# A change to a kernel

A Trainium2 kernel in raw Bass. Each change is traced through the code before it is run; then its result is given, and at the end why.

## The inputs

From the reference program:

~~~python
D_MODEL = 1024
BATCH = 1
SEQ = 512
DEPTH = 2
GRID_W = 64
NA_HEADS = 8
NA_HEAD_DIM = 64
NA_WIN_ROWS = 8
NA_WIN_COLS = 16
MLA_HEADS = 8
MLA_Q_RANK = 256
MLA_KV_RANK = 128
MLA_NOPE_DIM = 64
MLA_ROPE_DIM = 32
MLA_V_DIM = 64
ROPE_THETA = 10000.0
D_FF = 4 * D_MODEL
Q_BLOCK = 128
NORM_EPS = 1e-6
NA_WIDTH = NA_HEADS * NA_HEAD_DIM
MLA_WIDTH = MLA_HEADS * MLA_V_DIM
IN_SIZES = (NA_WIDTH, NA_WIDTH, NA_WIDTH, MLA_Q_RANK, MLA_KV_RANK, MLA_ROPE_DIM, 2 * D_MODEL)
IN_COLS = sum(IN_SIZES)
RPB_ROWS = 2 * NA_WIN_ROWS - 1
RPB_COLS = 2 * NA_WIN_COLS - 1
DEPTH_2 = 1
HEAD_DIM = 64
MIX_WIDTH = D_MODEL
GROUP_WIDTH = MIX_WIDTH // 4
CONV_WIDTH = 3
POOL_WINDOWS = (2, 4, 8, 16)
POOL_GROUP = GROUP_WIDTH // len(POOL_WINDOWS)
DSA_HEADS = GROUP_WIDTH // HEAD_DIM
IDX_HEADS = 8
IDX_DIM = 64
DSA_TOPK_MAX = 256
MOBA_HEADS = GROUP_WIDTH // HEAD_DIM
MOBA_BLOCK = 256
MOBA_TOPB_MAX = 3
REL_BUCKETS = 32
REL_MAX_DIST = 128
N_ATTN_HEADS = DSA_HEADS + MOBA_HEADS
def setup_inputs(seed=0):
    out = dict(first_inputs(seed))
    for name, value in second_inputs(seed + 1).items():
        if name != "x":
            out[name + "_2"] = value
    return out
def setup_inputs(seed=0):
    import zlib
    import numpy as np
    out = dict(_drawn_inputs(seed))
    spreads = {}
    factors = {'b_gate': 8.0,
     'rpb': 7.759,
     'g_q': 8.0,
     'g_kv': 3.471,
     'pool_scale_2': 3.005,
     'g_ple_2': 23.337}
    for name, (base, spread) in spreads.items():
        noise = np.random.default_rng([zlib.crc32(name.encode()), seed]).standard_normal(out[name].shape)
        drawn = base * np.exp(spread * noise) if base else spread * noise
        out[name] = __import__('jax').numpy.asarray(drawn.astype(out[name].dtype))
    for name, factor in factors.items():
        out[name] = (out[name] * factor).astype(out[name].dtype)
    return out
~~~

## The kernel

This version passes the check below. Parts that the changes do not touch are left out, as marked.

~~~python
from collections import Counter
from contextlib import ExitStack, contextmanager
import numpy as np
import concourse.bass as bass
from concourse import mybir
F32 = mybir.dt.float32
F32R = mybir.dt.float32r
I32 = mybir.dt.int32
ALU = mybir.AluOpType
ACT = mybir.ActivationFunctionType
AX = mybir.AxisListType
P = 128
D = 1024
S = 512
KT = D // P
TT = S // P
DEPTH = 2
CH = 2048
NEG = -1.0e30
TAKEN = -3.0e38
EPS = 1e-6
ROWS, COLS = 8, 64
NAH = MLAH = 8
HD = 64
C_Q, C_K, C_V, C_CQ, C_CKV, C_UQ, C_UKV = 0, 2, 4, 6, 7, 8, 9
# ... lines 26 to 32 stand in the diff
ADA_LAY = 4
V_GMIX, V_GMLP, V_BG, V_GQ, V_GKV, NV1 = 0, 8, 16, 32, 34, 35
W_GF, W_PRE, W_PS, W_CW, W_MPOST, W_FPRE, W_FPOST, W_PLE, NV2 = 0, 8, 16, 18, 24, 32, 40, 48, 56
M_SHA, M_SCA, M_GA, M_SHM, M_SCM, M_GM = (NV1 + 8 * i for i in range(6))
class View:
    def __init__(self, eng, made, per, entered):
        self.eng, self.made, self.per, self.entered = eng, made, per, entered
# ... lines 40 to 51 left out
    def next(self, name, k=1, unit=1):
        self.n[name] += k * unit
        return self.value(name, self.n[name])
    def count(self, name, k):
        return self.value(name, self.n[name] + k)
    def skip(self, name, k=1):
        self.n[name] += k
    def own(self, name):
        return self.value(name, self.p[name])
    def tick(self, name, unit=1):
        frame = 0 if self.l is None else 3 if self.last else 2 if self.j is not None else 1
        self.made[name][frame] += unit
        self.p[name] += unit
        return unit
# ... lines 66 to 83 left out
        for name, (_, _, ff) in self.per.items():
# ... lines 85 to 93 left out
def build(nc, per, a, out):
    made = {n: [0, 0, 0, 0] for n in SIGNALS}
    with ExitStack() as ctx:
# ... lines 97 to 105 left out
        lin_full = sem("lin_full")
        lin_out = sem("lin_out")
# ... lines 108 to 111 left out
        hi_ready = sem("hi_ready")
        act_ready = sem("act_ready")
# ... lines 114 to 130 left out
        small2_in = sem("small2_in")
# ... lines 132 to 134 left out
        ix_full = sem("ix_full")
        ix_relu = sem("ix_relu")
        ix_used = sem("ix_used")
        ya_ready = sem("ya_ready")
        pool_d = sem("pool_d")
# ... lines 140 to 144 left out
        sems = dict(osplit_ready=osplit_ready, act_ready=act_ready, o_copied=o_copied)
# ... lines 146 to 168 left out
        act_hi = fixed("act_hi", [KT, S], F32R)
        act_lo = fixed("act_lo", [KT, S], F32R)
# ... lines 171 to 180 left out
        cur = fixed("cur", [NV1 + 48])
        scl = fixed("scl", [2, KT])
        vec1 = fixed("vec1", [DEPTH, NV1])
        vec2 = fixed("vec2", [NV2])
# ... lines 185 to 192 left out
        iw = fixed("iw", [TT, 8])
# ... lines 194 to 199 left out
        def at(name, kb, shape, dt=F32):
            off = arena0 + int(kb * 1024)
            assert off + 4 * int(np.prod(shape)) <= arena_end, (name, kb, arena0, arena_end)
            return nc.alloc_sbuf_tensor_at(name, [P] + shape, dt, offset=off)
# ... lines 204 to 243 left out
        zc = at("zc", 0, [8, S])
        zq = at("zq", 16, [8, S])
        iq = at("iq", 32, [4, S])
        ik = at("ik", 40, [S])
        V2 = at("V2", 42, [TT, S])
        wide = at("wide", 50, [8, S])
        selm = at("selm", 66, [1152])
        ixr = at("ixr", 70.5, [2, S])
        p2_sb = at("p2_sb", 0, [4, S])
        pt2_sb = at("pt2_sb", 8, [2, S])
        s2_sb = at("s2_sb", 12, [2, S])
        relT = at("relT", 16, [8])
# ... lines 256 to 262 stand in the diff
        h2_hi = at("h2_hi", 0, [H2T, S], F32R)
        h2_lo = at("h2_lo", 44, [H2T, S], F32R)
        fraw = nc.alloc_sbuf_tensor_at("fraw", [P, KT, S], F32, offset=nc.sbuf_base + (-nc.sbuf_base) % 64 + 16384)
        pin = at("pin", 0, [TT, 256])
        pT = at("pT", 4, [2, S])
        pT_hi = at("pT_hi", 8, [2, S], F32R)
        pT_lo = at("pT_lo", 12, [2, S], F32R)
        pg = at("pg", 16, [KT, S])
        outb = at("outb", 32, [TT, D])
        ps = ctx.enter_context(nc.psum_tensor("ps", [P, 8, 512], F32))
        B_S, B_T, B_O, B_N = 2, 4, 6, 7
# ... lines 274 to 295 left out
        for h in [4, 5, 6, 7, 0, 1, 2, 3]:
            r0 = 64 * (h % 2)
            zt = (0 if h < 4 else 4) + (h % 4) // 2
            for q in range(TT):
                n = P * (q + 1)
                s0 = (0, 0, 256, 640)[q]
# ... lines 302 to 312 left out
        def _(sp):
# ... lines 314 to 317 left out
            for dst, src in ((ident, "ident"), (ones, "ones"), (namask, "namask"), (vec1, "vec1"),
                             (vec2, "vec2"), (modf, "bada"), (cT, "cT"), (invf, "invf")):
                sp.dma_start(dst if dst is modf else dst[:], a[src]).then_inc(consts_in, v.tick("consts_in", 16))
# ... lines 321 to 336 left out
        def _(pool):
# ... lines 338 to 343 left out
        def _(act):
            v = View(act, made, per, mlp_entered)
            sc = nc.scalar
            def split_hi(c):
                k = c % 2
                if v.l is None:
                    n = 16 * (c // 2 + 1)
                else:
                    if v.last and c >= C2_END:
                        return
                    n = v.l * (8 * C_LAYER) + 16 * (c // 2 + 1)
                    if v.j is not None:
                        n = n + v.j * 64
                act.wait_ge(raw_landed[k], n)
                sc.activation(whi[:, k, :], raw[:, k, :], ACT.Copy).then_inc(w_hi, 1)
            def evac(i, dst, func=ACT.Copy, rows=slice(0, P), cols=S, **kw):
                act.wait_ge(lin_full, v.next("lin_full"))
                sc.activation(dst, ps[rows, i % 2, 0:cols], func, **kw).then_inc(lin_out, v.tick("lin_out"))
                act.wait_ge(lin_out, v.own("lin_out"))
                v.skip("lin_out")
            def square(t, src):
                if t >= 2:
                    act.wait_ge(sum_step, v.next("sum_step"))
                sc.activation(sq[:, t % 2, :], src, ACT.Square).then_inc(sq_ready, v.tick("sq_ready"))
                if t == KT - 1:
                    act.wait_ge(sum_step, v.next("sum_step", 2))
            def norm(n_tiles, dim, src=None, hi=None, shift=None):
                for t in range(n_tiles if src else 0):
                    if t >= 2:
                        act.wait_ge(sq_used, v.next("sq_used"))
                    sc.activation(sq[:, t % 2, :], src(t), ACT.Square).then_inc(sq_ready, v.tick("sq_ready"))
                act.wait_ge(sq_used, v.next("sq_used", min(2, n_tiles) if src else 1))
                sc.activation(std[:], ps[:, B_N, :], ACT.Sqrt, bias=eps[:, 0:1],
                              scale=1.0 / dim).then_inc(std_ready, v.tick("std_ready"))
                act.wait_ge(std_ready, v.own("std_ready"))
                for t in range(n_tiles if hi else 0):
                    act.wait_ge(scaled_ready, v.next("scaled_ready"))
                    if shift is None:
                        ins = sc.activation(hi(t), tmp[:, t % 2, :], ACT.Copy)
                    else:
                        ins = sc.activation(hi(t), tmp[:, t % 2, :], ACT.Identity, bias=shift(t))
                    ins.then_inc(hi_ready, v.tick("hi_ready"))
            def load_ada(h):
                act.dma_start(ada2[:, h % 2, :],
                              a["w_ada"][bass.ds(v.l * (KT * ADA_LAY) + (KT * ADA_PRO + h), 1)]
                              .rearrange("o p f -> (o p) f")).then_inc(ada2_landed[h % 2], 16)
            def attend(units, p, pt, sb, n=0, ada0=None):
                for i in range(len(units) + 4):
                    if i < len(units):
                        w = units[i]["n"]
                        biased = units[i]["bias"] is not None
                        act.wait_ge(max_ready, v.count("max_ready", i + 1))
                        src = sb[:, i % 2, 0:w] if biased else ps[:, B_S + i % 2, 0:w]
                        sc.activation(p[:, i % 4, 0:w], src, ACT.Exp, bias=nmax[:, i % 4, :],
                                      scale=-1.0 if biased else 1.0,
                                      accum_out=rsum[:, i % 4, :]).then_inc(exp_done, v.tick("exp_done"))
                    u = i - 3
                    if 0 <= u < len(units):
                        w = units[u]["n"]
                        act.wait_ge(pt_full, v.count("pt_full", u + 1))
                        if u >= 2:
                            act.wait_ge(pv_done, v.count("pv_done", u - 1))
                        sc.activation(pt[:, u % 2, 0:w], ps[:, B_T + u % 2, 0:w],
                                      ACT.Copy).then_inc(pt_copied, v.tick("pt_copied"))
                    u = i - 4
                    if units is b2_units and u >= 0 and u % 8 == 7:
                        act.wait_ge(pv_done, v.count("pv_done", u + 1))
                        sc.activation(act_hi[:, (6, 7, 4, 5)[u // 8], :], ps[:, B_O, :],
                                      ACT.Copy).then_inc(o_hi, v.tick("o_hi"))
# ... lines 413 to 426 left out
            sc.activation(csig[:], cT[:], ACT.Sigmoid).then_inc(c_sig, v.tick("c_sig"))
            act.wait_ge(c_sig, v.own("c_sig"))
            act.wait_ge(ang_ready, v.next("ang_ready"))
            sc.activation(sinT[:], ang[:, 0, :], ACT.Sin)
            sc.activation(cosT[:], ang[:, 1, :], ACT.Sin).then_inc(sin_done, v.tick("sin_done"))
            act.wait_ge(sin_done, v.own("sin_done"))
            for t in range(KT):
                evac(t, x[:, t, :])
                square(t, x[:, t, :])
            for c in range(2):
# ... lines 437 to 448 stand in the diff
                        evac(n, (QT if c < C_K else KTn)[:, 2 * (c % 2) + i, :],
                             scale=HD ** -0.5 if c < C_K else 1.0)
                        n += 1
                    split_hi(c + 2)
                for c in range(C_V, C_CQ):
                    for t in range(TT):
                        evac(n, Ve[:, t, 256 * (c - C_V):256 * (c - C_V) + 256], cols=256)
                        n += 1
                    split_hi(c + 2)
# ... lines 458 to 472 left out
                for t in range(4):
                    act.wait_ge(lin_full, v.next("lin_full"))
                    b = ps[:, n % 2, :]
                    sc.activation(qT[0:64, 2 * t, :], b[0:64, :], ACT.Copy, scale=96 ** -0.5)
                    sc.activation(qT[0:64, 2 * t + 1, :], b[64:128, :], ACT.Copy,
                                           scale=96 ** -0.5).then_inc(lin_out, v.tick("lin_out"))
# ... lines 479 to 486 left out
                for t in range(4):
                    act.wait_ge(lin_full, v.next("lin_full"))
                    b = ps[:, n % 2, :]
                    sc.activation(kT[0:64, 2 * t, :], b[0:64, :], ACT.Copy)
                    sc.activation(kT[0:64, 2 * t + 1, :], b[64:128, :], ACT.Copy).then_inc(lin_out, v.tick("lin_out"))
# ... lines 492 to 501 left out
                for br in range(2):
                    for t in range(4):
                        sc.activation(os_hi[:, t, :], (o_na, o_mla)[br][:, t, :], ACT.Copy).then_inc(osplit_hi, v.tick("osplit_hi"))
# ... lines 505 to 521 left out
                for t in range(KT):
                    sc.activation(act_hi[:, t, :], merged[:, t, :], ACT.Copy).then_inc(hi_ready, v.tick("hi_ready"))
                    act.wait_ge(hi_ready, v.own("hi_ready"))
# ... lines 525 to 536 left out
                norm(KT, D, hi=lambda t: act_hi[:, t, :],
                     shift=lambda t: cur[:, M_SHM + t:M_SHM + t + 1])
                with v.ff():
                    for c in range(4):
                        for i in range(2):
                            t = 2 * c + i
                            evac(n + t, rel_u[:, t % 2, :], ACT.Relu)
                            if t:
                                act.wait_ge(square_ready, v.next("square_ready"))
                                sc.activation(hid_hi[:, t - 1, :], squ[:, (t - 1) % 2, :],
                                                       ACT.Copy).then_inc(hi_ready, v.tick("hi_ready"))
                                act.wait_ge(hi_ready, v.own("hi_ready"))
                        split_hi(C_FF + c + 2)
                    act.wait_ge(square_ready, v.next("square_ready"))
                    sc.activation(hid_hi[:, 7, :], squ[:, 1, :], ACT.Copy).then_inc(hi_ready, v.tick("hi_ready"))
                    act.wait_ge(hi_ready, v.own("hi_ready"))
                    residual(n + KT, C_FF + 4, M_GM)
            for dst, src in ((relT, "relT"), (onehot, "onehot"), (poolw, "poolw"), (pcnt, "pcnt"),
                             (caus, "caus")):
                d = dst[0:32] if dst is relT or dst is onehot else dst[:]
                act.dma_start(d, a[src]).then_inc(small2_in, v.tick("small2_in", 16))
            norm(KT, D)
            for t in range(KT):
                act.wait_ge(scaled_ready, v.next("scaled_ready"))
                sc.activation(x[:, t, :].rearrange("p (r c) -> p r c", r=ROWS),
                                       tmp[:, t % 2, :].rearrange("p (c r) -> p r c", r=ROWS),
                                       ACT.Copy).then_inc(permuted, v.tick("permuted"))
# ... lines 564 to 567 left out
            act.wait_ge(lin_full, v.next("lin_full"))
            sc.activation(relrow[0:8, P - 1:P - 1 + S], ps[0:8, 0, :], ACT.Copy).then_inc(lin_out, v.tick("lin_out"))
            act.wait_ge(lin_out, v.own("lin_out"))
            act.wait_ge(lin_out, v.next("lin_out"))
            act.dma_start(relscr[:, 0:P - 1 + S], relrow[0:8, 0:P - 1 + S]).then_inc(rel_out, v.tick("rel_out", 16))
            act.wait_ge(rel_out, v.next("rel_out", 1, 16))
            for h in range(8):
# ... lines 575 to 615 stand in the diff
                for t in range(KT):
                    act.wait_ge(x_ready, v.next("x_ready"))
                    square(t, x[:, t, :])
                norm(KT, D, hi=lambda t: act_hi[:, t, :])
            for t in range(KT):
                evac(n, mixr[:, t, :])
                n += 1
                if t % 2:
                    split_hi(C2_OUT + t // 2 + 2)
                square(t, mixr[:, t, :])
            norm(KT, D)
            added()
            for c in range(H2T):
                act.wait_ge(lin_full, v.next("lin_full"))
                sc.activation(std[:], ps[:, n % 2, :], ACT.Sigmoid)
                sc.activation(sq[:, 0, :], ps[:, n % 2, :], ACT.Copy).then_inc(lin_out, v.tick("lin_out"))
# ... lines 632 to 637 left out
                sc.activation(h2_hi[:, c, :], tmp[:, c % 2, :], ACT.Copy).then_inc(hi_ready, v.tick("hi_ready"))
                act.wait_ge(hi_ready, v.own("hi_ready"))
            for t in range(KT):
                act.wait_ge(half_used, v.next("half_used"))
                split_hi(C2_DOWN + 2 * t + 2)
                act.wait_ge(lin_full, v.next("lin_full"))
                sc.activation(fraw[:, t, :], ps[:, n % 2, :], ACT.Copy).then_inc(lin_out, v.tick("lin_out"))
# ... lines 645 to 655 left out
            for t in range(2):
                sc.activation(pT_hi[:, t, :], pT[:, t, :], ACT.Copy).then_inc(hi_ready, v.tick("hi_ready"))
                act.wait_ge(hi_ready, v.own("hi_ready"))
# ... lines 659 to 674 left out
            act.wait_ge(fin_out, v.next("fin_out", TT, 16))
        @block.vector
        def _(dve):
# ... lines 678 to 682 left out
            def low(dst, src, hi, done):
                ve.tensor_tensor(dst, src, hi.bitcast(F32), ALU.subtract).then_inc(sems[done], v.tick(done))
                dve.wait_ge(sems[done], v.own(done))
            def norm(n_tiles, src, scale, hi, lo, shift=None):
                dve.wait_ge(std_ready, v.next("std_ready"))
                chain(ve.reciprocal(rstd[:], std[:]))
                for t in range(n_tiles + 1):
                    if t < n_tiles:
                        ve.scalar_tensor_tensor(tmp[:, t % 2, :], src(t), scale(t), rstd[:],
                                                         ALU.mult, ALU.mult).then_inc(scaled_ready, v.tick("scaled_ready"))
                        dve.wait_ge(scaled_ready, v.own("scaled_ready"))
                    if t:
                        dve.wait_ge(hi_ready, v.next("hi_ready"))
                        h = hi(t - 1).bitcast(F32)
                        if shift is None:
                            ins = ve.tensor_tensor(lo(t - 1), tmp[:, (t - 1) % 2, :], h, ALU.subtract)
                        else:
                            ins = ve.scalar_tensor_tensor(lo(t - 1), tmp[:, (t - 1) % 2, :],
                                                          shift(t - 1), h, ALU.add, ALU.subtract)
                        ins.then_inc(act_ready, v.tick("act_ready"))
                        dve.wait_ge(act_ready, v.own("act_ready"))
# ... lines 704 to 724 left out
            def topk_round(m):
                t = m // 16 + 1
                s0, n = (0, 256, 640)[t - 1], P * (t + 1)
                sc = selm[:, s0:s0 + n]
                if m % 16 == 0:
                    chain(ve.tensor_tensor(sc[:, n - P:n], sc[:, n - P:n], caus[:], ALU.add))
                chain(ve.max(top8[:], sc))
                chain(ve.match_replace(sc, top8[:], sc, TAKEN))
                if m % 16 == 15:
                    chain(ve.tensor_scalar(sc, sc, TAKEN, NEG, ALU.not_equal, ALU.mult))
# ... lines 735 to 744 left out
            def modulation(summed, h):
                k = h % KT
                dve.wait_ge(ada2_landed[h % 2], v.l * (8 * KT * ADA_LAY) + 16 * (h // 2 + 1))
                if k == 0:
                    if h % (2 * KT):
                        dve.wait_ge(lin_full, v.next("lin_full"))
# ... lines 751 to 758 left out
            def attend(units, p, sb, obuf, summed=None, h0=0):
                for i in range(len(units) + 4):
                    if i < len(units):
# ... lines 762 to 765 left out
                        dve.wait_ge(s_full, v.count("s_full", i + 1))
                        src = ps[:, B_S + i % 2, 0:n]
                        if u["sel"] is not None:
                            chain(ve.tensor_tensor(sb[:, i % 2, 0:n], src, u["sel"], ALU.add))
                            src = sb[:, i % 2, 0:n]
# ... lines 771 to 781 left out
                    if 0 <= w < len(units):
                        n = units[w]["n"]
                        dve.wait_ge(exp_done, v.count("exp_done", w + 1))
                        chain(ve.reciprocal(rinv[:, w % 4, :], rsum[:, w % 4, :]))
                        ve.tensor_scalar(p[:, w % 4, 0:n], p[:, w % 4, 0:n], rinv[:, w % 4, :], None,
                                         ALU.mult).then_inc(p_ready, v.tick("p_ready"))
                    w = i - 4
                    if w >= 0 and w % 8 == 7:
                        dve.wait_ge(pv_done, v.count("pv_done", w + 1))
                        if units is b2_units:
                            dve.wait_ge(o_hi, v.next("o_hi"))
                            t = (6, 7, 4, 5)[w // 8]
                            low(act_lo[:, t, :], ps[:, B_O, :], act_hi[:, t, :], "o_copied")
                        else:
# ... lines 796 to 803 stand in the diff
                v.skip("pv_done", len(units))
            ve.memset(eps[:], EPS)
            dve.wait_ge(c_sig, v.next("c_sig"))
            ve.tensor_tensor(cact[:], cT[:], csig[:], ALU.mult).then_inc(cact_ready, 1)
            dve.wait_ge(cact_ready, 1)
            dve.wait_ge(pos_in, v.next("pos_in", 1, 16))
# ... lines 810 to 812 left out
            chain(ve.tensor_scalar(ang[:, 0, :], kk[:, 0, :], invf[:, 0:1], None, ALU.mult))
            big = 12582912.0
            chain(ve.tensor_scalar(kk[:, 0, :], ang[:, 0, :], 0.5 / np.pi, 0.0, ALU.mult, ALU.add))
# ... lines 816 to 826 left out
            ve.tensor_scalar(ang[:, 0, :], ang[:, 0, :], invf[:, 1:2], None, ALU.mult).then_inc(ang_ready, v.tick("ang_ready"))
# ... lines 828 to 830 left out
            with dve.Fori(0, ADA_PRO // 2) as i:
# ... lines 832 to 845 left out
                ve.tensor_tensor(modf[:, bass.ds(16 * i, 16)], ps[:, B_N, 0:16],
                                 modf[:, bass.ds(16 * i, 16)], ALU.add).then_inc(ada_taken, 1)
            dve.wait_ge(ada_taken, ADA_PRO // 2)
            with v.layers():
# ... lines 850 to 896 left out
                ve.scalar_tensor_tensor(scl[:, 1, :], cur[:, M_SCM:M_SCM + 8], 1.0,
                                        cur[:, V_GMLP:V_GMLP + 8], ALU.add,
                                        ALU.mult).then_inc(vec2_ready, v.tick("vec2_ready"))
                dve.wait_ge(vec2_ready, v.own("vec2_ready"))
                for br in range(2):
                    o = (o_na, o_mla)[br]
                    dve.wait_ge(lin_out, v.count("lin_out", 0))
# ... lines 904 to 919 left out
                for t in range(KT):
                    dve.wait_ge(hi_ready, v.next("hi_ready"))
                    low(act_lo[:, t, :], merged[:, t, :], act_hi[:, t, :], "act_ready")
                def residual():
                    for t in range(KT + 1):
                        if t < KT:
                            dve.wait_ge(lin_out, v.next("lin_out"))
                            ve.tensor_tensor(x[:, t, :], x[:, t, :], ybuf[:, t % 2, :],
                                             ALU.add).then_inc(x_ready, v.tick("x_ready"))
# ... lines 929 to 935 left out
                with v.ff():
                    for t in range(KT + 1):
                        if t < KT:
                            dve.wait_ge(lin_out, v.next("lin_out"))
                            ve.tensor_tensor(squ[:, t % 2, :], rel_u[:, t % 2, :],
                                                      rel_u[:, t % 2, :], ALU.mult).then_inc(square_ready, v.tick("square_ready"))
                            dve.wait_ge(square_ready, v.own("square_ready"))
                        if t:
                            dve.wait_ge(hi_ready, v.next("hi_ready"))
# ... lines 945 to 949 left out
            for t in range(KT):
                if t >= 2:
                    dve.wait_ge(permuted, v.next("permuted"))
                ve.scalar_tensor_tensor(tmp[:, t % 2, :], x[:, t, :],
                                                 vec2[:, W_GF + t:W_GF + t + 1], rstd[:],
                                                 ALU.mult, ALU.mult).then_inc(scaled_ready, v.tick("scaled_ready"))
                dve.wait_ge(scaled_ready, v.own("scaled_ready"))
            dve.wait_ge(permuted, v.next("permuted", 2))
            for t in range(KT):
                add_square(t)
            ve.memset(relrow[0:8, 0:P - 1], NEG).then_inc(rel_ready, v.tick("rel_ready"))
            dve.wait_ge(rel_ready, v.own("rel_ready"))
# ... lines 962 to 969 stand in the diff
                for k in (1, 0):
# ... lines 971 to 979 stand in the diff
                    ve.tensor_copy(dst[:, 0:d], src[:, 0:d])
                    chain(ve.tensor_tensor(dst[:, d:S], src[:, d:S], src[:, 0:S - d], ALU.add))
                    src = dst
                    wins.append(dst)
                for k, r in enumerate((slice(0, 64), slice(64, P))):
                    win = wins[2 * t + k]
                    chain(ve.tensor_tensor(win[r], win[r], pcnt[r, t, :], ALU.mult))
# ... lines 987 to 1014 stand in the diff
            for t in range(KT):
                add_square(t)
            norm_add(mixr, W_MPOST)
            norm(KT, lambda t: x[:, t, :], lambda t: vec2[:, W_FPRE + t:W_FPRE + t + 1],
                 lambda t: act_hi[:, t, :], lambda t: act_lo[:, t, :])
            for c in range(H2T):
                dve.wait_ge(lin_out, v.next("lin_out", 2))
                chain(ve.tensor_tensor(tmp[:, c % 2, :], sq[:, 0, :], std[:], ALU.mult))
                ve.tensor_tensor(tmp[:, c % 2, :], tmp[:, c % 2, :], sq[:, 1, :], ALU.mult).then_inc(prod_ready, v.tick("prod_ready"))
                dve.wait_ge(prod_ready, v.own("prod_ready"))
                dve.wait_ge(hi_ready, v.next("hi_ready"))
                low(h2_lo[:, c, :], tmp[:, c % 2, :], h2_hi[:, c, :], "act_ready")
# ... lines 1027 to 1033 left out
            for t in range(2):
                dve.wait_ge(hi_ready, v.next("hi_ready"))
                low(pT_lo[:, t, :], pT[:, t, :], pT_hi[:, t, :], "act_ready")
            v.skip("lin_out", KT)
            for t in range(KT):
                dve.wait_ge(lin_out, v.next("lin_out"))
                chain(ve.tensor_tensor(pg[:, t, :], pg[:, t, :], ybuf[:, t % 2, :], ALU.mult))
                ve.tensor_tensor(x[:, t, :], x[:, t, :], pg[:, t, :], ALU.add).then_inc(x_ready, v.tick("x_ready"))
                dve.wait_ge(x_ready, v.own("x_ready"))
        @block.tensor
        def _(pe):
            v = View(pe, made, per, mlp_entered)
            te = nc.tensor
            def bank(n):
                if v.n["lin_out"] >= 1:
                    pe.wait_ge(lin_out, v.count("lin_out", -1))
                v.skip("lin_out")
                return ps[:, n % 2, :]
            def chunk(c):
                n = v.l * C_LAYER + (c + 1)
                if v.j is not None:
                    n = n + v.j * 8
                pe.wait_ge(w_split, n)
                return whi[:, c % 2, :], wlo[:, c % 2, :]
            def three(out, w, a, start, stop, swap=False):
                (wh, wl), (ah, al) = w, a
                if swap:
                    (wh, wl), (ah, al) = a, w
# ... lines 1062 to 1068 stand in the diff
                    return three(b, (wh[:, o:o + P], wl[:, o:o + P]), src(k), k == 0, k == kts - 1)
# ... lines 1070 to 1076 stand in the diff
                                ins.then_inc(lin_full, v.tick("lin_full"))
                    return n + tiles
                for i in range(tiles):
                    b = bank(n + i)
                    for k in range(kts):
                        if i == 0 and wait is not None:
# ... lines 1083 to 1090 stand in the diff
                    for k in range(kts):
                        o = k * cols + (cols - width)
                        ah, al = src(k)
                        ins = three(b[:, 0:width], (wh[:, o:o + width], wl[:, o:o + width]),
# ... lines 1095 to 1100 stand in the diff
                    pe.wait_ge(sq_ready, v.next("sq_ready"))
                    te.matmul(ps[:, B_N, :], ones[:], sq[:, t % 2, :], start=(t == 0),
                              stop=(t == n_tiles - 1)).then_inc(sq_used, v.tick("sq_used"))
            def norm_x(steps=KT):
                pe.wait_ge(sum_step, v.next("sum_step", steps))
                v.skip("sq_ready", steps)
                te.matmul(ps[:, B_N, :], ones[:], ssum[:], start=True,
                          stop=True).then_inc(sq_used, v.tick("sq_used"))
            def attend(units, p, pt, n=0, acc=None):
                for i in range(len(units) + 4):
                    if i < len(units):
                        u = units[i]
                        if i >= 2:
                            pe.wait_ge(exp_done, v.count("exp_done", i - 1))
                        te.matmul(ps[:, B_S + i % 2, 0:u["n"]], u["q"], u["k"], start=True,
                                  stop=True).then_inc(s_full, v.tick("s_full"))
                    if acc is not None and i in (15, len(units) + 2):
# ... lines 1118 to 1123 left out
                        ins.then_inc(lin_full, v.tick("lin_full"))
                    w = i - 3
                    if 0 <= w < len(units):
                        pe.wait_ge(p_ready, v.count("p_ready", w + 1))
                        if w >= 2:
                            pe.wait_ge(pt_copied, v.count("pt_copied", w - 1))
# ... lines 1130 to 1134 left out
                    if w >= 0:
                        u = units[w]
                        if w % 8 == 0 and w:
                            pe.wait_ge(o_copied, v.count("o_copied", w // 8))
                        pe.wait_ge(pt_copied, v.count("pt_copied", w + 1))
# ... lines 1140 to 1150 left out
            pe.wait_ge(x_in, v.next("x_in", TT, 16))
            for t in range(KT):
# ... lines 1153 to 1155 left out
                ins.then_inc(lin_full, v.tick("lin_full"))
# ... lines 1157 to 1166 left out
            with v.layers():
                norm_x(0)
                n = linear(0, C_Q, 2, KT, 256, h, wait="act_ready")
# ... lines 1170 to 1173 left out
                pe.wait_ge(lin_out, v.count("lin_out", 0))
# ... lines 1175 to 1182 left out
                n = linear(n, C_UQ, 8, 2, 1024, cn, wait="act_ready")
                pe.wait_ge(act_ready, v.next("act_ready"))
# ... lines 1185 to 1187 left out
                pe.wait_ge(lin_out, v.count("lin_out", 0))
# ... lines 1189 to 1192 left out
                for br in range(2):
                    for c in range(4):
                        n = linear(n, (C_GNA, C_GMLA)[br] + c, 2, KT, 256, h)
                    for c in range(2):
                        n = linear(n, (C_BNA, C_BMLA)[br] + c, 4, 4, 512, os,
                                   wait="osplit_ready" if c == 0 else None)
# ... lines 1199 to 1208 stand in the diff
            norm_x(0)
            pe.wait_ge(small2_in, v.next("small2_in", 5, 16))
            v.skip("lin_out")
# ... lines 1212 to 1221 stand in the diff
                    o = 256 * k + P
                    ins = three(b[:, 8 * t:8 * t + 8], (wh[:, o:o + 8], wl[:, o:o + 8]),
                                (act_hi[:, k, P * t:P * t + P], act_lo[:, k, P * t:P * t + P]),
# ... lines 1225 to 1245 stand in the diff
            for c in range(4):
                n = linear(n, C2_OUT + c, 2, KT, 256, h)
            norm_x()
            norm_x()
            for c in range(H2T):
                n = linear(n, C2_GU + c, 2, KT, 256, h, wait="act_ready" if c == 0 else None)
            for t in range(KT):
                b = bank(n)
                for half in range(2):
                    wh, wl = chunk(C2_DOWN + 2 * t + half)
                    for k in range(11):
                        kk_ = 11 * half + k
                        if t == 0:
                            pe.wait_ge(act_ready, v.next("act_ready"))
# ... lines 1260 to 1263 left out
                ins.then_inc(lin_full, v.tick("lin_full"))
# ... lines 1265 to 1268 left out
            for t in range(2):
# ... lines 1270 to 1272 left out
                ins.then_inc(lin_full, v.tick("lin_full"))
                n += 1
            for c in range(4):
                n = linear(n, C2_PG + c, 2, KT, 256, h, wait="act_ready" if c == 0 else None)
            n = linear(n, C2_PP, KT, 2, 1024, lambda k: (pT_hi[:, k, :], pT_lo[:, k, :]),
                       wait="act_ready")
            pe.wait_ge(x_ready, v.next("x_ready", 3 * KT))
            for t in range(TT):
                for k in range(2):
# ... lines 1282 to 1285 left out
                    ins.then_inc(lin_full, v.tick("lin_full"))
# ... lines 1287 to 1316 left out
def chunks(w, cols):
    k, n = w.shape
    c = w.reshape(k // P, P, n // cols, cols).transpose(2, 1, 0, 3).reshape(n // cols, P, -1)
    return np.pad(c, ((0, 0), (0, 0), (0, CH - c.shape[2])))
def columns(v):
    return v.reshape(-1, P).T
def kernel(**inputs):
# ... lines 1324 to 1326 left out
    stream, vec1 = [], []
    for l in range(DEPTH):
# ... lines 1329 to 1335 left out
        stream.append(chunks(np.concatenate([
            uq[:, :, :64].reshape(256, 512), uq[:, :, 64:].reshape(256, 256),
            np.concatenate([uq[:, :, 80:], uq[:, :, 64:80]], 2).reshape(256, 256)], 1), 1024))
        ukv = i["w_ukv"][l].reshape(P, 8, 128)
        stream.append(chunks(np.concatenate([ukv[:, :, :64].reshape(P, 512),
                                             ukv[:, :, 64:].reshape(P, 512)], 1), 1024))
        for k, br in enumerate(("w_br_na", "w_br_mla")):
            stream += [chunks(w[:, 1952 + D * k:1952 + D * k + D], 256), chunks(i[br][l], 512)]
        stream.append(chunks(i["w_out"][l], 256))
        for j in range(FFJ):
            stream += [chunks(i["w_ff1"][l][:, D * j:D * j + D], 256),
                       chunks(i["w_ff2"][l][D * j:D * j + D], 256)]
        vec1.append(np.concatenate([columns(i[k][l]) for k in ("g_mix", "g_mlp", "b_gate", "g_q", "g_kv")], 1))
# ... lines 1349 to 1357 stand in the diff
    down = chunks_down(i["w_down_2"][0])
    stream += [down, chunks(i["w_ple_gate_2"][0], 256), chunks(i["w_ple_proj_2"][0], 1024)]
    stream = np.concatenate(stream)
    assert stream.shape == (N_CHUNK, P, CH)
    ada = i["w_ada"].reshape(DEPTH, KT, P, 6, D).transpose(0, 3, 1, 2, 4).reshape(-1, P, D)
    rpb = np.zeros((DEPTH, NAH, 16, 48), np.float32)
    rpb[:, :, :15, 16:47] = i["rpb"]
    rpb = rpb.reshape(DEPTH, NAH, -1)[:, :, ::-1]
    poolw = np.zeros((P, 2, P), np.float32)
# ... lines 1367 to 1369 left out
    vec2 = np.concatenate([columns(v) for v in (
# ... lines 1371 to 1391 left out
~~~

## The check

Each version is built for the chip and then run in the instruction-level simulator with its race detector on. The run must end, and the outputs must be finite and agree with the reference within bounds. A version can fail by a data race, a semaphore race, a deadlock, NaN or inf, wrong values, a read of memory that it has not written, or a refusal by the build. The simulator fills memory that was never written with NaN and refuses most reads of bytes that still belong to an earlier tile. The race detector takes semaphore waits and drains, with what follows from them, as order. Queue order serves between TensorE's matmuls and transposes, except in the row-tile case below; on another engine it does not order a compute instruction's write after an earlier compute instruction's read, whatever the distance. It also counts as data races, when nothing orders them, two engines on one PSUM bank and 32-partition quadrant, reads included; two matmuls from different row tiles of one tiling mode into one bank and quadrant; and two Pool instructions in which different Q7 cores both read or both write the same 16 partitions, the cores being counted from each operand's start partition. A wait on an engine's compute instruction covers its earlier compute instructions. Most reads of SBUF or PSUM bytes last written under another tensor's name are refused, padding included.

## Change 1, to the kernel above

~~~diff
--- before.py
+++ after.py
@@ -26,7 +26,7 @@
 C_GNA, C_BNA, C_GMLA, C_BMLA, C_OUT, C_FF = 10, 14, 16, 20, 22, 26
 FFJ = 4
 C_LAYER = C_FF + 8 * FFJ
-C2_Z, C2_VI, C2_OUT, C2_GU, C2_DOWN, C2_PG, C2_PP, C2_END = 0, 10, 13, 17, 39, 55, 59, 60
+C2_IX, C2_Z, C2_V, C2_OUT, C2_GU, C2_DOWN, C2_PG, C2_PP, C2_END = 0, 3, 11, 13, 17, 39, 55, 59, 60
 H2T = 22
 N_CHUNK = DEPTH * C_LAYER + C2_END
 ADA_PRO = 4
@@ -256,7 +256,7 @@
         onehot = at("onehot", 17, [S])
         relrow = at("relrow", 20, [640])
         caus = at("caus", 85, [P])
-        poolw = at("poolw", 70.5, [2, P])
+        poolw = at("poolw", 86, [2, P])
         pcnt = at("pcnt", 74.5, [2, S])
         ct = at("ct", 78.5, [3, S])
         mixr = at("mixr", 0, [KT, S])
@@ -437,12 +437,12 @@
                 split_hi(c)
             with v.layers():
                 act.wait_ge(vec_ready, v.next("vec_ready"))
+                norm(KT, D, hi=lambda t: act_hi[:, t, :],
+                     shift=lambda t: cur[:, M_SHA + t:M_SHA + t + 1])
+                for h in range(2):
+                    load_ada(h)
                 for h in range(NAH):
                     act.dma_start(relt[:, h, :], rpb_rows(v.l, h)).then_inc(bias_in, v.tick("bias_in", 16))
-                for h in range(2):
-                    load_ada(h)
-                norm(KT, D, hi=lambda t: act_hi[:, t, :],
-                     shift=lambda t: cur[:, M_SHA + t:M_SHA + t + 1])
                 n = 0
                 for c in range(C_Q, C_V):
                     for i in range(2):
@@ -575,41 +575,43 @@
                 act.dma_start(wide[:, h, :], rel_wide(h)).then_inc(wide_in, v.tick("wide_in", 16))
             norm(KT, D, hi=lambda t: act_hi[:, t, :])
             n = 1
-            for c in range(10):
+            for c in range(2):
                 for i in range(2):
-                    dst = zc[:, 2 * c + i, :] if c < 4 else zq[:, 2 * c - 8 + i, :] if c < 8 \
-                        else iq[:, 2 * c - 16 + i, :]
-                    evac(n, dst, scale=HD ** -0.5 if c in (4, 6) else 1.0)
+                    evac(n, iq[:, 2 * c + i, :])
                     n += 1
                 split_hi(c + 2)
             evac(n, ik[:])
             n += 1
             evac(n, iw[:].rearrange("p t h -> p (t h)"), cols=32, scale=8 ** -0.5 * 64 ** -0.5)
             n += 1
-            split_hi(C2_VI + 2)
-            for c in range(2):
-                for t in range(TT):
-                    evac(n, V2[:, t, 256 * c:256 * c + 256], cols=256)
-                    n += 1
-                split_hi(C2_VI + c + 3)
-            for t in range(2):
-                act.wait_ge(ya_ready, v.next("ya_ready"))
-                sc.activation(act_hi[:, t, :], zc[:, t, :], ACT.Copy).then_inc(hi_ready, v.tick("hi_ready"))
-                act.wait_ge(hi_ready, v.own("hi_ready"))
-            for t in range(2):
-                evac(n, zc[:, 6 + t, :], scale=vec2[:, W_PS + t:W_PS + t + 1])
-                n += 1
-            for t in range(2):
-                sc.activation(act_hi[:, 2 + t, :], zc[:, 6 + t, :], ACT.Copy).then_inc(hi_ready, v.tick("hi_ready"))
-                act.wait_ge(hi_ready, v.own("hi_ready"))
-            for m in range(24):
+            split_hi(C2_Z + 1)
+            def index_relu(m):
                 t = m // 8 + 1
                 act.wait_ge(ix_full, v.next("ix_full"))
                 if m >= 2:
                     act.wait_ge(ix_used, v.next("ix_used"))
                 sc.activation(ixr[:, m % 2, 0:P * (t + 1)], ps[:, B_S + m % 2, 0:P * (t + 1)],
-                                       ACT.Relu).then_inc(ix_relu, v.tick("ix_relu"))
-                act.wait_ge(ix_relu, v.own("ix_relu"))
+                              ACT.Relu).then_inc(ix_relu, v.tick("ix_relu"))
+            for c in range(8):
+                for i in range(2):
+                    dst = zc[:, 2 * c + i, :] if c < 4 else zq[:, 2 * c - 8 + i, :]
+                    evac(n, dst, scale=HD ** -0.5 if c in (4, 6) else 1.0)
+                    n += 1
+                    index_relu(2 * c + i)
+                split_hi(C2_Z + c + 2)
+            for t in range(2):
+                evac(n, zc[:, 6 + t, :], scale=vec2[:, W_PS + t:W_PS + t + 1])
+                n += 1
+            for c in range(2):
+                for t in range(TT):
+                    evac(n, V2[:, t, 256 * c:256 * c + 256], cols=256)
+                    n += 1
+                    index_relu(16 + TT * c + t)
+                split_hi(C2_V + c + 2)
+            act.wait_ge(ya_ready, v.next("ya_ready", 2))
+            for t in range(4):
+                sc.activation(act_hi[:, t, :], zc[:, t if t < 2 else 4 + t, :],
+                              ACT.Copy).then_inc(hi_ready, v.tick("hi_ready"))
             act.wait_ge(ix_used, v.next("ix_used", 2))
             attend(b2_units, p2_sb, pt2_sb, s2_sb)
             def added():
@@ -796,8 +798,7 @@
                             ve.tensor_copy(obuf[:, w // 8, :], ps[:, B_O, :]).then_inc(
                                 o_copied, v.tick("o_copied"))
                     if units is b2_units and i < 16:
-                        for m in range(3 * i, 3 * i + 3):
-                            topk_round(m)
+                        topk_round(32 + i)
                 dve.wait_ge(o_copied, v.own("o_copied"))
                 v.skip("s_full", len(units))
                 v.skip("exp_done", len(units))
@@ -962,8 +963,8 @@
             norm(KT, lambda t: x[:, t, :], lambda t: vec2[:, W_PRE + t:W_PRE + t + 1],
                  lambda t: act_hi[:, t, :], lambda t: act_lo[:, t, :])
             dve.wait_ge(small2_in, v.next("small2_in", 5, 16))
-            dve.wait_ge(lin_out, v.next("lin_out", 1 + 16))
-            for t in range(2):
+            v.skip("lin_out", 1)
+            def convolution(t):
                 cw = lambda k: vec2[:, W_CW + 2 * k + t:W_CW + 2 * k + t + 1]
                 chain(ve.tensor_tensor(ct[:, 0, :], zc[:, t, :], zc[:, 2 + t, :], ALU.mult))
                 chain(ve.tensor_scalar(ct[:, 1, :], ct[:, 0, :], cw(2), None, ALU.mult))
@@ -971,9 +972,10 @@
                     d = 2 - k
                     chain(ve.scalar_tensor_tensor(ct[:, 1, d:S], ct[:, 0, 0:S - d], cw(k),
                                                   ct[:, 1, d:S], ALU.mult, ALU.add))
-                ve.tensor_tensor(zc[:, t, :], ct[:, 1, :], zc[:, 4 + t, :], ALU.mult).then_inc(ya_ready, v.tick("ya_ready"))
+                ve.tensor_tensor(zc[:, t, :], ct[:, 1, :], zc[:, 4 + t, :],
+                                 ALU.mult).then_inc(ya_ready, v.tick("ya_ready"))
                 dve.wait_ge(ya_ready, v.own("ya_ready"))
-            for t in range(2):
+            def pooling(t):
                 src, wins = zc[:, 6 + t, :], []
                 for k in range(4 if t else 2):
                     d, dst = 2 ** k, ct[:, k % 3, :]
@@ -987,28 +989,32 @@
                     ins = ve.tensor_tensor(zc[r, 6 + t, :], win[r], zc[r, 6 + t, :], ALU.subtract)
                 ins.then_inc(pool_d, v.tick("pool_d"))
                 dve.wait_ge(pool_d, v.own("pool_d"))
-            dve.wait_ge(pool_d, v.next("pool_d", 2))
-            dve.wait_ge(lin_out, v.next("lin_out", 14))
-            for t in range(2):
-                dve.wait_ge(hi_ready, v.next("hi_ready"))
-                low(act_lo[:, t, :], zc[:, t, :], act_hi[:, t, :], "act_ready")
-            dve.wait_ge(lin_out, v.next("lin_out", 2))
-            for t in range(2):
-                dve.wait_ge(hi_ready, v.next("hi_ready"))
-                low(act_lo[:, 2 + t, :], zc[:, 6 + t, :], act_hi[:, 2 + t, :], "act_ready")
+            dve.wait_ge(lin_out, v.next("lin_out", 6))
             for m in range(24):
                 t, h = m // 8 + 1, m % 8
                 s0, n = (0, 256, 640)[t - 1], P * (t + 1)
-                sc = selm[:, s0:s0 + n]
+                score = selm[:, s0:s0 + n]
                 dve.wait_ge(ix_relu, v.next("ix_relu"))
                 if h == 0:
-                    ins = ve.tensor_scalar(sc, ixr[:, m % 2, 0:n], iw[:, t, 0:1], None, ALU.mult)
+                    ins = ve.tensor_scalar(score, ixr[:, m % 2, 0:n], iw[:, t, 0:1], None, ALU.mult)
                 else:
-                    ins = ve.scalar_tensor_tensor(sc, ixr[:, m % 2, 0:n], iw[:, t, h:h + 1], sc,
-                                                  ALU.mult, ALU.add)
+                    ins = ve.scalar_tensor_tensor(score, ixr[:, m % 2, 0:n], iw[:, t, h:h + 1],
+                                                  score, ALU.mult, ALU.add)
                 ins.then_inc(ix_used, v.tick("ix_used"))
                 dve.wait_ge(ix_used, v.own("ix_used"))
-                dve.wait_ge(ix_used, v.next("ix_used"))
+                if m == 7:
+                    dve.wait_ge(lin_out, v.next("lin_out", 8))
+                if m in (8, 9):
+                    convolution(m - 8)
+                elif m in (10, 11):
+                    pooling(m - 10)
+                if m >= 8:
+                    for r in range(2):
+                        topk_round(2 * (m - 8) + r)
+            dve.wait_ge(lin_out, v.next("lin_out", 8 + 2 + 8))
+            for t in range(4):
+                dve.wait_ge(hi_ready, v.next("hi_ready"))
+                low(act_lo[:, t, :], zc[:, t if t < 2 else 4 + t, :], act_hi[:, t, :], "act_ready")
             dve.wait_ge(wide_in, v.next("wide_in", 8, 16))
             attend(b2_units, p2_sb, s2_sb, None)
             v.skip("lin_out", KT)
@@ -1062,7 +1068,7 @@
                 te.matmul(out, wh, ah, start=start, stop=False)
                 te.matmul(out, wh, al, start=False, stop=False)
                 return te.matmul(out, wl, ah, start=False, stop=stop)
-            def linear(n, c, tiles, kts, cols, src, wait=None, each=None):
+            def linear(n, c, tiles, kts, cols, src, wait=None, after=None):
                 wh, wl = chunk(c)
                 def part(b, i, k):
                     o = k * cols + P * i
@@ -1070,7 +1076,10 @@
                 if wait is not None and tiles == 2:
                     b = [bank(n), bank(n + 1)]
                     for k in range(kts):
-                        pe.wait_ge(sems[wait], v.next(wait))
+                        if isinstance(wait, list):
+                            pe.wait_ge(act_ready, wait[k])
+                        else:
+                            pe.wait_ge(sems[wait], v.next(wait))
                         for i in range(2):
                             ins = part(b[i], i, k)
                             if k == kts - 1:
@@ -1083,8 +1092,10 @@
                             pe.wait_ge(sems[wait], v.next(wait))
                         ins = part(b, i, k)
                     ins.then_inc(lin_full, v.tick("lin_full"))
+                    if after:
+                        after()
                 return n + tiles
-            def by_token(n, c, kts, cols, src, width):
+            def by_token(n, c, kts, cols, src, width, after=None):
                 wh, wl = chunk(c)
                 for t in range(TT):
                     b = bank(n + t)
@@ -1095,6 +1106,8 @@
                                     (ah[:, P * t:P * t + P], al[:, P * t:P * t + P]),
                                     k == 0, k == kts - 1, swap=True)
                     ins.then_inc(lin_full, v.tick("lin_full"))
+                    if after:
+                        after()
                 return n + TT
             def norm(n_tiles):
                 for t in range(n_tiles):
@@ -1199,10 +1212,11 @@
                 for c in range(4):
                     n = linear(n, C_OUT + c, 2, KT, 256, h, wait="act_ready" if c == 0 else None)
                 norm_x()
-                pe.wait_ge(act_ready, v.next("act_ready", KT))
+                normed = [v.next("act_ready") for _ in range(KT)]
                 hid = lambda k: (hid_hi[:, k, :], hid_lo[:, k, :])
                 with v.ff():
-                    for c in range(4):
+                    n = linear(n, C_FF, 2, KT, 256, h, wait=normed)
+                    for c in range(1, 4):
                         n = linear(n, C_FF + c, 2, KT, 256, h)
                     for c in range(4, 8):
                         n = linear(n, C_FF + c, 2, KT, 256, hid, wait="act_ready" if c == 4 else None)
@@ -1212,10 +1226,10 @@
             te.matmul(ps[0:8, 0, :], relT[0:32, :], onehot[0:32, 0:S], start=True, stop=True).then_inc(lin_full, v.tick("lin_full"))
             norm_x()
             n = 1
-            for c in range(10):
-                n = linear(n, c, 2, KT, 256, h, wait="act_ready" if c == 0 else None)
-            n = linear(n, C2_VI, 1, KT, 256, h)
-            wh, wl = chunk(C2_VI)
+            for c in range(2):
+                n = linear(n, C2_IX + c, 2, KT, 256, h, wait="act_ready" if c == 0 else None)
+            n = linear(n, C2_IX + 2, 1, KT, 256, h)
+            wh, wl = chunk(C2_IX + 2)
             b = bank(n)
             for t in range(TT):
                 for k in range(KT):
@@ -1225,21 +1239,27 @@
                                 k == 0, k == KT - 1, swap=True)
             ins.then_inc(lin_full, v.tick("lin_full"))
             n += 1
-            for c in (1, 2):
-                n = by_token(n, C2_VI + c, KT, 256, h, 256)
-            pe.wait_ge(pool_d, v.next("pool_d", 2))
-            for t in range(2):
-                b = bank(n)
-                te.matmul(b, poolw[:, t, :], zc[:, 6 + t, :], start=True, stop=True).then_inc(lin_full, v.tick("lin_full"))
-                n += 1
-            pe.wait_ge(lin_out, v.count("lin_out", 0))
-            for m in range(24):
+            index = iter(range(24))
+            def index_product():
+                m = next(index)
                 t, hh = m // 8 + 1, m % 8
                 r = slice(64 * (hh % 2), 64 * (hh % 2) + 64)
                 if m >= 2:
                     pe.wait_ge(ix_relu, v.next("ix_relu"))
                 te.matmul(ps[:, B_S + m % 2, 0:P * (t + 1)], iq[r, hh // 2, P * t:P * t + P],
-                                   ik[r, 0:P * (t + 1)], start=True, stop=True).then_inc(ix_full, v.tick("ix_full"))
+                          ik[r, 0:P * (t + 1)], start=True, stop=True).then_inc(ix_full, v.tick("ix_full"))
+            pe.wait_ge(lin_out, v.count("lin_out", -1))
+            for c in range(8):
+                n = linear(n, C2_Z + c, 2, KT, 256, h, after=index_product)
+            pe.wait_ge(pool_d, v.next("pool_d", 2))
+            for t in range(2):
+                b = bank(n)
+                te.matmul(b, poolw[:, t, :], zc[:, 6 + t, :], start=True,
+                          stop=True).then_inc(lin_full, v.tick("lin_full"))
+                n += 1
+            for c in range(2):
+                n = by_token(n, C2_V + c, KT, 256, h, 256, after=index_product)
+            pe.wait_ge(lin_out, v.count("lin_out", 0))
             pe.wait_ge(ix_relu, v.next("ix_relu", 2))
             attend(b2_units, p2_sb, pt2_sb)
             pe.wait_ge(act_ready, v.next("act_ready", 4))
@@ -1349,9 +1369,10 @@
     w = i["w_in_2"][0]
     o = np.cumsum([0] + [256] * 7 + [512, 64, 8, 256, 256, 256])
     part = lambda k: w[:, o[k]:o[k + 1]]
-    for k in (0, 1, 2, 3, 4, 5, 10, 11, 7):
+    stream.append(chunks(part(7), 256))
+    stream.append(chunks(np.concatenate([part(8), part(8), part(9), np.zeros((D, 120), w.dtype)], 1), 256))
+    for k in (0, 1, 2, 3, 4, 5, 10, 11):
         stream.append(chunks(part(k), 256))
-    stream.append(chunks(np.concatenate([part(8), part(8), part(9), np.zeros((D, 120), w.dtype)], 1), 256))
     stream += [chunks(part(6), 256), chunks(part(12), 256), chunks(i["w_out_2"][0], 256)]
     gu = i["w_gate_up_2"][0].reshape(D, 2, H2T, P).transpose(0, 2, 1, 3).reshape(D, -1)
     stream.append(chunks(gu, 256))
~~~

### Trace

1. Hunks in diff order.
 - Constants: C2_IX=0, C2_Z=3, C2_V=11, C2_OUT=13.
 - `poolw` moves from 70.5 to 86 KiB.
 - ACT layer start: the norm now precedes `load_ada` and the `relt` DMAs (`ada2_landed`, `bias_in`).
 - ACT block 2: iq/ik/iw first, then z tiles with `index_relu` (banks 2, 3, `ixr`), pool tiles, V2 with `index_relu`, then four copies to `act_hi`.
 - DVE attend: one top-k round, `32 + i`, per unit.
 - DVE block 2: `convolution`, `pooling` and 32 rounds move into the index loop; `lin_out` waits are regrouped.
 - PE: `linear` takes a wait list and `after`; `by_token` takes `after`; feed-forward uses `normed`; block 2 is reordered.
 - Host: stream order changes.

2. Chunks. The host pushes part(7) (512 columns, chunks 0-1), then 8|8|9 (chunk 2), then parts 0-5, 10, 11 (chunks 3-10), then 6 and 12 (11-12), then w_out at 13. PE reads `C2_IX + c`, `C2_IX + 2`, `C2_Z + c`, `C2_V + c`: these agree. Scale indices c = 4 and 6 still name parts 4 and 10, as before. `split_hi`: 2, 3, then `C2_Z + 1` = 4, then 5..12, then 13, 14; the output stage goes on with 15. Each comes after the evacuation of the chunk two earlier, so the PE is done with that `whi` slot.

3. Does `poolw` fit at 86? It takes 1 KiB, ending at 87. `h2_lo` ends at 44 + 44 = 88 and passes the `arena_end` assert. `caus` ends at 85.5 and `ct` at 84.5, so neither meets it. The move is needed: `ixr` covers 70.5 to 74.5 and is now written before the pool matmuls. Which block 1 tile held 86 to 87 KiB is left out. The DMA is issued after `residual`, whose last evacuation implies that the PE finished; a DVE reader there is not visible.

4. Layer start. Can the later DMAs starve anyone? A cycle needs DVE to wait `bias_in` or `ada2_landed` before it gives `scaled_ready`. `modulation` holds the `ada2_landed` wait and takes part in attention (`summed`). The `bias_in` wait stands in left-out lines. For overwrites, a later issue only adds order on ACT's side.

5. Feed-forward. `normed` holds eight values made outside `v.ff()`, and the counter ends where `next(..., KT)` left it, so the later `hid` waits keep their values. At j = 0 the PE waits for value k, then reads `act_hi[k]` and `act_lo[k]`; DVE ticks `act_ready` after the low write, which followed `hi_ready`. At j = 1..3 these values are already passed, with `act_hi` unchanged. The two tiles accumulate in banks n%2 and (n+1)%2, each with its own start. `bank(n + 1)` needs tile n-1 evacuated, which ACT does without needing tile n. ACT cannot write `rel_u` before DVE ends its norm, because `lin_full` of tile 0 comes at k = 7.

6. PE/ACT pairing in block 2. PE banks: rel, 4 iq, ik, iw = 7. `pe.wait_ge(lin_out, v.count("lin_out", -1))` waits for six, i.e. through ik; only iw is missing and the PE does not read it. Z: 16 tiles, `linear` with wait None takes the loop that calls `after()`, so products 0..15. Then two pool tiles, then eight V tiles with 16..23: 24 calls of `next(index)`. ACT evacuates z tile 2c+i then relu 2c+i, two pool tiles, then V tile and relu `16 + TT * c + t`. Both n run 1, 5, 6, 7, 23, 25, 33, so parities agree.

7. Index banks. Product m writes bank 2 + m%2. At m = 2 it waits `ix_relu` 1, so relu 0 has read bank 2; at m = 12, 11; at m = 23, 22; the closing `next("ix_relu", 2)` reaches 24 before attend. Row tiles: m%2 equals hh%2, so bank 2 always gets rows 0-63 and bank 3 rows 64-127. The 128-row matmuls use banks 0 and 1. No two row tiles meet in a bank.

8. `ixr` without the removed own-wait. Relu m (m ≥ 2) waits `ix_used` m-1: DVE has used m-2, having waited its `ix_relu`. That orders both the write-after-read and ACT's write after its own earlier write. After the loop `next("ix_used", 2)` brings 24. DVE's removed second `ix_used` wait repeated the own wait.

9. Is there a cycle at `pool_d`? PE waits `pool_d` 2 after product 15. DVE gives it at m = 11, needing `ix_relu` 12. ACT's relu 11 needs `ix_used` 10 and product 11, issued already. At m = 7 DVE waits `lin_out` 8 more; ACT evacuated z tile 7 before relu 7, which DVE has waited. ACT then waits on `lin_full` of the pool tile, which the PE can supply. No cycle.

10. DVE counts: skip 1, +6 = 7 (iq, ik, iw, so `iw` is ready), +8 = 15 (zc 0..7, so convolution and pooling inputs are complete), +18 = 33 (8 zq, 2 pool, 8 V). The 33rd implies every V matmul has read `act_lo`, so `low` may overwrite it. ACT overwrites `act_hi` after its last V evacuation, which waited for `lin_full`. `zc[6+t]`: DVE pooling, PE read after `pool_d`, ACT write after `lin_full`: ordered.

11. Top-k. Scores for t = 1 are complete at m = 7, and rounds 0..15 run at m = 8..15. Scores for t = 2 are complete at m = 15, and rounds 16..31 run at m = 16..23. Attend runs 32..47 at i = 0..15. Heads 4-7 fill units 0..15; heads 0-3 begin at 16, after round 47. The score slices 0:256, 256:640, 640:1152 are disjoint, and `small2_in` precedes the `caus` read. All 48 rounds occur once.

12. Overlays. `p2_sb`, `pt2_sb`, `s2_sb` cover zc, 0 to 16 KiB. DVE waits four `hi_ready`, and each `low` waits its own, before attend writes `s2_sb`; ACT writes `p2_sb` only after `max_ready`, so its unwaited copies are ordered too. `zq` (16 to 32) covers `relT`, `onehot`, `relrow`, all consumed before `rel_out` was met. PE takes `act_ready` 4 after attend, matching four lows.

13. Weighing. No fault follows from the printed lines. The riskiest new access is ACT's write of `ixr[:, m % 2]` amid interleaved work without an own wait, closed by `act.wait_ge(ix_used, v.next("ix_used"))`. What remains open is the left-out `bias_in` wait and the former tenant of 86 KiB. The forecast is a pass.

Verdict before the run: it passes the check (chance of passing: 86 in 100).

### Result

The version passed the check.

## Why change 1 passed

A near version deadlocked:

~~~text
DeadlockException: Deadlock detected!
simulate(): machine quiescent with 43 timeline(s) still parked — deadlock:
  core 0 I-10438: parked on SemWait { wait: SyncWait { sync_type: semaphore, id: 137, ant_name: Some("ix_relu"), wait_mode: sem_ge_imm, wait_value: Some(11), wait_reg: None }, receive_overhead_ns: 29 }
  core 0 I-1045
~~~

From that version to this one:

~~~diff
--- before.py
+++ after.py
@@ -1004,5 +1004,4 @@
                 dve.wait_ge(ix_used, v.own("ix_used"))
                 if m == 7:
-                    dve.wait_ge(small2_in, v.next("small2_in", 5, 16))
                     dve.wait_ge(lin_out, v.next("lin_out", 8))
                 if m in (8, 9):
~~~

The place most easily broken is the new index loop on the Vector engine, since ACT can run at most two products ahead of it and PE at most four. It waits once for the five small inputs, `dve.wait_ge(small2_in, v.next("small2_in", 5, 16))`, ahead of `v.skip("lin_out", 1)`. The printed ACT loop issues five DMAs, each ticking 16, so 80 is reached, and `pcnt` and `caus` are in before `pooling` and `topk_round` read them.

The near version kept that wait and repeated it under `if m == 7:`. `next` advances its count on each call, so the second wait asks for 160 where 80 arrive. The Vector engine stops with `ix_used` at 8. ACT's relu 9 needs 8 and passes, making `ix_relu` 10; relu 10 needs `ix_used` 9 and parks. PE product 12 waits for `ix_relu` 11, which is the value in the message. The message prints no engine for that wait; the count makes PE likely.

The deciding rule comes from the code: each `next` claims fresh increments. With the single wait, the loop goes on to `lin_out`, `convolution` and `pooling`, which supply `pool_d` to the PE.

On a chip. No chip run of this version is shown, and a pass in the simulator leaves that open.

The trace in hindsight. Step 9 decided it, with steps 7, 8 and 10: the product, relu and use counts leave no cycle, and the `lin_out` sums 7, 15 and 33 match the evacuations. Step 11 touched the near version's fault only with "small2_in precedes the caus read"; it did not set the five DMAs, 80 in all, against the single wait. Steps 3 and 4 rested on left-out lines, for the former user of 86 KiB and the `bias_in` wait. The pass settles both doubts for the simulated run.

To carry over. When work moves into an interleaved loop and takes its waits along, count every `next` on each semaphore against the ticks made, since a wait left at the old place and repeated at the new one asks for increments that never come.
